# A change to a kernel

A Trainium2 kernel in raw Bass. Each change is traced through the code before it is run; then its result is given, and at the end why.

## The inputs

From the reference program:

~~~python
D_MODEL = 1024
BATCH = 1
SEQ = 256
DEPTH = 1
DEC_BATCH = 8
DEC_SEQ = 4
PAST_LEN = 2048
PAGE_SIZE = 128
N_META = 16
EPS = 1e-6
NEG_INF = -1e30
A_HEADS = 8
A_KV_HEADS = 2
A_HEAD_DIM = 64
A_GROUP = A_HEADS // A_KV_HEADS
WINDOW = 128
ATTN_BLOCK = 128
ROPE_THETA = 500000.0
ROPE_DIM = A_HEAD_DIM // 4
META_PAD = ATTN_BLOCK - N_META
B_HEADS = 4
B_KEY_DIM = 64
B_VAL_DIM = 128
GATE_RANK = 16
GATE_NORMALIZER = 16.0
GLA_CHUNK = 64
PEER_HEADS = 8
PEER_KEYS = 128
PEER_EXPERTS = PEER_KEYS * PEER_KEYS
PEER_QDIM = 128
PEER_HALF = PEER_QDIM // 2
PEER_TOPK = 16
PEER_BLOCK = 256
A_Q_WIDTH = A_HEADS * A_HEAD_DIM
A_KV_WIDTH = A_KV_HEADS * A_HEAD_DIM
B_QK_WIDTH = B_HEADS * B_KEY_DIM
B_V_WIDTH = B_HEADS * B_VAL_DIM
PROJ_SIZES = (A_Q_WIDTH, A_KV_WIDTH, A_KV_WIDTH, B_QK_WIDTH, B_QK_WIDTH, B_V_WIDTH, B_V_WIDTH, GATE_RANK, D_MODEL, D_MODEL)
PROJ_COLS = sum(PROJ_SIZES)
kernel_name = 'hybrid_swa_gla_peer_step'
_drawn_inputs = setup_inputs
def setup_inputs(seed: int = 0) -> dict:
    key = jax.random.key(seed)
    ks = jax.random.split(key, 21)
    def nrm(k, shape, scale):
        return jax.random.normal(k, shape, jnp.float32) * scale
    return {
        'x_prompt': nrm(ks[0], (BATCH, SEQ, D_MODEL), 1.0),
        'x_sample': nrm(ks[1], (DEC_BATCH, DEC_SEQ, D_MODEL), 1.0),
        'cache_k_window': nrm(ks[2], (DEPTH, DEC_BATCH, WINDOW, A_KV_HEADS, A_HEAD_DIM), 1.0),
        'cache_v_window': nrm(ks[3], (DEPTH, DEC_BATCH, WINDOW, A_KV_HEADS, A_HEAD_DIM), 1.0),
        'state_gla': nrm(ks[4], (DEPTH, DEC_BATCH, B_HEADS, B_KEY_DIM, B_VAL_DIM), 0.5),
        'meta_tokens': nrm(ks[5], (N_META, D_MODEL), 1.0),
        'g_norm_mix': 1.0 + nrm(ks[6], (DEPTH, D_MODEL), 0.05),
        'w_in': nrm(ks[7], (DEPTH, D_MODEL, PROJ_COLS), D_MODEL ** -0.5),
        'w_gate_up': nrm(ks[8], (DEPTH, GATE_RANK, B_QK_WIDTH), GATE_RANK ** -0.5),
        'b_gate': nrm(ks[9], (DEPTH, B_QK_WIDTH), 0.1),
        'attn_sinks': nrm(ks[10], (DEPTH, A_HEADS), 0.5),
        'g_gla_norm': 1.0 + nrm(ks[11], (DEPTH, B_VAL_DIM), 0.05),
        'w_branch_a': nrm(ks[12], (DEPTH, A_Q_WIDTH, D_MODEL), A_Q_WIDTH ** -0.5),
        'w_branch_b': nrm(ks[13], (DEPTH, B_V_WIDTH, D_MODEL), B_V_WIDTH ** -0.5),
        'w_out': nrm(ks[14], (DEPTH, D_MODEL, D_MODEL), D_MODEL ** -0.5),
        'g_norm_ffn': 1.0 + nrm(ks[15], (DEPTH, D_MODEL), 0.05),
        'w_peer_q': nrm(ks[16], (DEPTH, D_MODEL, PEER_HEADS * PEER_QDIM), D_MODEL ** -0.5),
        'peer_sub_keys': nrm(ks[17], (DEPTH, PEER_HEADS, 2, PEER_KEYS, PEER_HALF), PEER_HALF ** -0.5),
        'peer_u': nrm(ks[18], (DEPTH, PEER_EXPERTS, D_MODEL), D_MODEL ** -0.5),
        'peer_v': nrm(ks[19], (DEPTH, PEER_EXPERTS, D_MODEL), PEER_HEADS ** -0.5),
        'g_norm_final': 1.0 + nrm(ks[20], (D_MODEL,), 0.05),
    }
def setup_inputs(seed=0):
    import zlib
    import numpy as np
    out = dict(_drawn_inputs(seed))
    spreads = {}
    factors = {'attn_sinks': 8.0}
    for name, (base, spread) in spreads.items():
        noise = np.random.default_rng([zlib.crc32(name.encode()), seed]).standard_normal(out[name].shape)
        drawn = base * np.exp(spread * noise) if base else spread * noise
        out[name] = __import__('jax').numpy.asarray(drawn.astype(out[name].dtype))
    for name, factor in factors.items():
        out[name] = (out[name] * factor).astype(out[name].dtype)
    return out
~~~

## The kernel

This version passes the check below. Parts that the changes do not touch are left out, as marked.

~~~python
from contextlib import ExitStack
import numpy as np
import concourse.bass as bass
from concourse import mybir
F32 = mybir.dt.float32
F32R = mybir.dt.float32r
I32 = mybir.dt.int32
U32 = mybir.dt.uint32
ALU = mybir.AluOpType
ACT = mybir.ActivationFunctionType
AX_X = mybir.AxisListType.X
P = 128
D = 1024
KT = D // P
SEQ, META, DEC_B, DEC_T = 256, 16, 8, 4
SAMP = DEC_B * DEC_T
PAST, META_PAD, WINDOW = 2048, 112, 128
AH, AKV, AD = 8, 2, 64
AG = AH // AKV
ROPE = AD // 4
THETA = 500000.0
BH, BK, BV = 4, 64, 128
CHUNK = 64
RANK = 16
PH, PK, TOPK = 8, 128, 16
# ... lines 26 to 30 left out
A, B, C = 0, 1, 2
# ... lines 32 to 34 left out
NT = 304
NO = 288
AB = 256
# ... lines 38 to 49 left out
def shape_constants():
# ... lines 51 to 88 left out
    half = 8 * np.arange(8)[:, None] + np.arange(P)[None] // 16
    e8 = (q[:, :, None] % 64 == half).reshape(P, -1).astype(np.float32)
    return np.concatenate([c[k] for k in CST] + [e8], 1)
SECOND_GATES = (4, 5, 6, 7, 0, 1, 2, 3)
def psum_jobs():
    jobs = [("gvecT", "v")]
# ... lines 95 to 105 left out
    jobs += [(f"scB.{j}", "v") for j in range(AG)]
    jobs += [("spT0", "v"), ("spT1", "v"), ("ga2", "a"), ("spv0", "v"), ("spv1", "v"), ("soT0", "v"), ("soT1", "v"),
             ("ga3", "a")]
# ... lines 109 to 119 stand in the diff
DRAINS = {k: [n for n, e in JOBS if e == k] for k in "vax"}
ORDINAL = {n: i + 1 for e in "vax" for i, n in enumerate(DRAINS[e])}
# ... lines 122 to 130 left out
TILE_OF = (C, A, A, A, A, B, B, B, B)
NQ = N_UNITS * GROUPS
SUM_BANK = {C: 4, A: 6, B: 4}
# ... lines 134 to 145 left out
SHARED = [(8, 1)[q // GROUPS] if q < 2 * GROUPS else 2 for q in range(NQ)]
SPREADS = [q for q in range(NQ) if q % GROUPS % SHARED[q] == 0]
# ... lines 148 to 157 stand in the diff
    return n + 1 if n == 0 else n + 2
FINALS = [(C, (0,)), (A, (0, 1, 2, 3)), (B, (0, 1)), (B, (2, 3))]
FULL_AT = [GROUPS, 5 * GROUPS, NQ - 16, NQ]
def route_at(n):
    return 40 + 16 * (n - 2)
# ... lines 163 to 176 stand in the diff
for _n in range(2, N_UNITS):
    if _n > 2:
# ... lines 179 to 182 left out
WORK.sort(key=lambda w: w[2])
WORK_AT = {w[0]: i for i, w in enumerate(WORK)}
WORK_DRAINS = {e: [w[0] for w in WORK if w[1] == e] for e in "va"}
# ... lines 186 to 192 stand in the diff
PIECES = {w[0]: pieces_of(w[0], w[2]) for w in WORK}
def pieces_from(q):
# ... lines 195 to 197 left out
def hybrid_step(nc, x_prompt, x_sample, cache_k, cache_v, state_gla, meta_tokens, g_mix, w_in, w_gate_up, b_gate,
                sinks, g_gla, w_a, w_b, w_out, g_ffn, w_pq, sub_keys, peer_uv, g_final, cst_in,
                y_prompt, y_sample, nk_prompt, nv_prompt, ns_prompt, nk_sample, nv_sample, ns_sample):
    with ExitStack() as ctx:
        def row_bytes(shape):
            return -(-4 * int(np.prod(shape[1:])) // 32) * 32
        def place(at, *tensors):
            found = []
            for name, shape, *dt in tensors:
                found.append(nc.alloc_sbuf_tensor_at(name, shape, *(dt or [F32]), offset=at))
                at += row_bytes(shape)
            assert at <= SB_END, (tensors[-1], at)
            return found, at
        def sem(name):
            return ctx.enter_context(nc.semaphore(name))
        ps = ctx.enter_context(nc.psum_tensor("ps", [P, 8, 512], F32))
        (cst, x, hT, gvec, gT, stat, xqc, gq, gfq, cstat, fst, keys), at = place(
            SB_BASE, ("cst", [P, CST_COLS]), ("x", [P, 2, D]), ("hT", [P, KT, NT]), ("gvec", [19, P]), ("gT", [P, 19]),
            ("stat", [P, 4, 4]), ("xqc", [P, 256]), ("gq", [P, 256]), ("gfq", [P, 256]),
            ("cstat", [P, 4]), ("fst", [P, 3, 4, 4]), ("keys", [P, PH, P]))
        (junk,), _ = place(at - 4096, ("junk", [P, 4, 256]))
        e8raw = junk[:, :, :].rearrange("p a b -> p (a b)")
        yat_at = at
        (yaT, ybT, mT, ring), room_at = place(at, ("yaT", [P, AG, NO]), ("ybT", [P, BH, NO]), ("mT", [P, KT, AB]),
                                              ("ring", [P, RING, 4096]))
# ... lines 223 to 225 left out
        (hrow, xc), _ = place(l_end, ("hrow", [P, 3, D]), ("xc", [P, D]))
        (kcT, vc, kt, ket, qs, so, pss), h_at = place(
            g_at, ("kcT", [P, DEC_B, P]), ("vc", [P, DEC_B, P]), ("kt", [P, 2, NT]), ("ket", [P, 2, NT]),
            ("qs", [P, 2, P]), ("so", [P, 2, P]), ("pss", [P, 2, 160]))
        (qsz,), _ = place(g_at, ("qsz", [P, BH, DEC_B, SAMP]))
# ... lines 231 to 243 stand in the diff
                            ("st", 5120), ("vb", 6144), ("ke", 3072), ("vblk", 4096), ("eb", 2432), ("oss", 192),
                            ("mq", 2432), ("lrT", 1216), ("wgu", 1024)):
            marks[name] = at
            at += shape
        assert at == end, (at, end)
        (kc,), _ = place(marks["st"], ("kc", [P, DEC_B, P]))
# ... lines 250 to 263 stand in the diff
        (qp,), _ = place(marks["vb"] + 4096 + 2048, ("qp", [P, 2, P]))
        (e8, cand, pick, lists, idx, wT), at = place(
            at, ("e8", [P, 8, P], F32R), ("cand", [P, 2, TOPK * TOPK]), ("pick", [P, 2, TOPK, TOPK]),
            ("lists", [P, 4, 8, TOPK]), ("idx", [P, N_UNITS, GROUPS], I32), ("wT", [P, N_UNITS, GROUPS]))
        (wz_all, dots, acts, sv, si, sif, fv, fpos, fij, fijf, eij, rt, wsum), at = place(
            h_at + 16384, ("wz", [P, NS, 32]), ("dots", [P, NS]), ("acts", [P, 2, NS]), ("sv", [P, 2, 2, TOPK]),
            ("si", [P, 2, 2, TOPK], U32), ("sif", [P, 2, TOPK]), ("fv", [P, 2, TOPK]), ("fpos", [P, 2, TOPK], U32),
# ... lines 271 to 277 stand in the diff
        (uv2, uv3), _ = place(t_at[2], ("uv2", [P, 2 * D]), ("uv3", [P, 2 * D]))
        (hlb, uv4), _ = place(ring_at + 32768, ("hlb", [P, 2, D], F32R), ("uv4", [P, 2 * D]))
        (uv5, uv6), _ = place(t_at[0], ("uv5", [P, 2 * D]), ("uv6", [P, 2 * D]))
        (uv7,), _ = place(mt_at, ("uv7", [P, 2 * D]))
        (h2, hla), _ = place(t_at[1], ("h2", [P, 2, D]), ("hla", [P, 2, D], F32R))
        (gffn,), _ = place(yat_at, ("gffn", [P, D]))
# ... lines 284 to 290 left out
        def C_(name):
            at, w = CST_AT[name]
            return cst[:, at:at + w]
        ident = C_("ident")
# ... lines 295 to 300 left out
        quarters_landed, keys_landed, e8_landed, gffn_landed = (sem(k) for k in ("quarters_landed", "keys_landed",
                                                                                "e8_landed", "gffn_landed"))
        mixer_out = sem("mixer_out")
# ... lines 304 to 306 left out
        filled = sem("bank_filled")
        drained = {"v": sem("bank_drained_v"), "a": sem("bank_drained_a"), "x": sem("list_drained")}
        v_step = sem("v_step")
        a_step = sem("a_step")
        zeroed = sem("zeroed")
# ... lines 312 to 322 left out
        merged, c_merged, decayed = sem("merged"), sem("c_merged"), sem("decayed")
        x2_ready = sem("x2_ready")
# ... lines 325 to 331 stand in the diff
        work_drained = {"v": sem("work_drained_v"), "a": sem("work_drained_a")}
        spread, dotted, gelu_done, factored, wz_ready, combined = (sem(k) for k in (
            "spread", "dotted", "gelu_done", "factored", "wz_ready", "combined"))
        xq_ready, acc_read = sem("xq_ready"), sem("acc_read")
# ... lines 336 to 341 stand in the diff
            return ps[:, AT[job] % 8, :]
        def release(ins, job):
            ins.then_inc(drained[DRAINER[job]], 1)
        def need(eng, *names):
            for name in names:
                eng.wait_ge(drained[DRAINER[name]], ORDINAL[name])
# ... lines 348 to 352 left out
        def work_release(ins, job):
            ins.then_inc(work_drained[WORK[WORK_AT[job]][1]], 1)
        def work_need(eng, job):
            eng.wait_ge(work_drained[WORK[WORK_AT[job]][1]], WORK_ORDINAL[job])
# ... lines 357 to 361 left out
        def unit_dmas(unit):
# ... lines 363 to 374 left out
            at = dict(q=Q0, vb=VB0, gb=GB0, qkb=QB0, ga0=GA0, ga1=GA0 + 512, gr0=GR0, gr1=GR0 + 512)[unit]
            return [(full, w_in_v[:, :, at:at + 512])]
        landed_at, total = {}, [0] * 7
        for name, i, _ in UNITS:
# ... lines 379 to 384 left out
        def _(sp):
            for dst, src in ((gvec[0:8, :], g_mix[0].rearrange("(k p) -> k p", p=P)),
                             (gvec[8:16, :], g_ffn[0].rearrange("(k p) -> k p", p=P)),
                             (gvec[16:18, :], b_gate[0].rearrange("(k p) -> k p", p=P)), (gvec[18:19, :], g_gla)):
                sp.dma_start(dst, src).then_inc(gains_landed, 16)
            sp.dma_start(x[:, A, :], x_prompt[0, 0:128, :]).then_inc(x_in[A], 16)
            sp.dma_start(x[:, B, :], x_prompt[0, 128:256, :]).then_inc(x_in[B], 16)
            sp.dma_start(xc[0:SAMP, :], x_sample.rearrange("b t d -> (b t) d")).then_inc(x_in[C], 16)
            sp.dma_start(xc[SAMP:SAMP + META, :], meta_tokens).then_inc(x_in[C], 16)
# ... lines 394 to 401 stand in the diff
                    sp.wait_ge(mixer_out, 16 * 4)
                for dst, src in unit_dmas(unit):
                    sp.dma_start(dst, src).then_inc(unit_landed[i], 16)
                if unit == "ga0":
                    sp.wait_ge(roped, 3)
                    need(sp, "kv0", "kv1", "kv2")
                    for c0, prompt, sample in ((512, nk_prompt, nk_sample), (640, nv_prompt, nv_sample)):
                        sp.dma_start(prompt[0, 0].rearrange("s g d -> s (g d)"),
                                     qkv[:, B, c0:c0 + P]).then_inc(mixer_out, 16)
                        sp.dma_start(sample[0, :, WINDOW - DEC_T:WINDOW].rearrange("b t g d -> b t (g d)"),
                                     qkv[0:SAMP, C, c0:c0 + P]).then_inc(mixer_out, 16)
                if unit == "gb":
                    for c in range(4):
                        cols, lanes = slice(256 * c, 256 * c + 256), slice(32 * c, 32 * c + 32)
# ... lines 416 to 421 left out
                    sp.dma_start(keys[:, :, :].rearrange("n h (c d) -> n h c d", c=2),
                                 sub_keys[0].rearrange("h c n d -> n h c d")).then_inc(keys_landed, 16)
                if unit == "wq1":
                    sp.wait_ge(states_ready, 4 * 5)
                    for p in range(2):
                        sp.dma_start(ns_prompt[0, 0, 2 * p:2 * p + 2].rearrange("h d e -> (h d) e"),
                                     st[:, 4, p, :]).then_inc(mixer_out, 16)
                    need(sp, "us1.1")
                    for p in range(2):
                        sp.dma_start(ns_sample[0, :, 2 * p:2 * p + 2].rearrange("b h d e -> (h d) b e"),
                                     s0[:, p]).then_inc(mixer_out, 16)
                    sp.wait_ge(filled, AT["kk1"] + 1)
                    sp.dma_start(e8raw, cst_in[:, CST_COLS:CST_COLS + E8_COLS]).then_inc(e8_landed, 16)
            sp.dma_start(gffn[:, :], g_ffn[0:1, :].broadcast_to([P, D])).then_inc(gffn_landed, 16)
            for i, (t, parts) in enumerate(FINALS):
                sp.wait_ge(y_ready, i + 1)
                n, p0 = len(parts), parts[0]
                rows = y_sample.rearrange("b t d -> (b t) d") if t == C else y_prompt[0, 128 * t + 32 * p0:128 * t + 32 * (p0 + n)]
                for c in range(4):
                    cols, lanes = slice(256 * c, 256 * c + 256), slice(32 * c, 32 * c + 32)
                    sp.dma_start(rows[:, cols].rearrange("(q r) e -> r q e", q=n), xq[t][lanes, p0:p0 + n]
                                 ).then_inc(y_out[i], 16)
            sp.wait_ge(mixer_out, 16 * N_MIX_OUT)
            for i in range(len(FINALS)):
                sp.wait_ge(y_out[i], 16 * 4)
            sp.wait_ge(cache_copied, 16 * 2)
        @block.gpsimd
        def _(pool):
# ... lines 450 to 452 left out
            for dst, src in ((wgu[:, :], w_gate_up[0]),
                             (sinkb[:, :], sinks[0:1, :].broadcast_to([P, AH]))):
                pool.dma_start(dst, src).then_inc(small_landed, 16)
            for dst, src in ((kc[:, :, :], cache_k[0].rearrange("b s g d -> s b (g d)")),
# ... lines 457 to 459 left out
                pool.dma_start(dst, src).then_inc(cache_landed, 16)
# ... lines 461 to 464 left out
            for buf in (kz, qh, qs, qzs, pz, atm, ats):
                pool.memset(buf[:], 0.0).then_inc(zeroed, 1)
            pool.wait_ge(zeroed, 7)
            need(pool, "vb2")
            pool.wait_ge(cst_landed, 16)
            pool.wait_ge(filled, AT["spv1"] + 1)
            for m in range(BH):
# ... lines 472 to 478 stand in the diff
            pool.wait_ge(filled, AT["o1"] + 1)
            pool.memset(hlc[:, :].bitcast(F32), 0.0).then_inc(zeroed, 1)
            pool.wait_ge(c_normed, 1)
# ... lines 482 to 489 stand in the diff
                u, s = q // GROUPS, slot_of(q)
# ... lines 491 to 493 left out
                elif q == GROUPS + 16:
                    pool.wait_ge(listed, 3)
# ... lines 496 to 502 stand in the diff
                    pool.wait_ge(work_filled, WORK_AT["wB3"] + 1)
# ... lines 504 to 506 left out
                at = 16 * w + g
# ... lines 508 to 513 left out
        def _(pe):
            def open_(job):
                assert AT[job] == pe_at[0], (job, JOBS[pe_at[0]])
                pe_at[0] += 1
                if AT[job] >= 8:
                    need(pe, JOBS[AT[job] - 8][0])
                return ps[:, AT[job] % 8, :]
            pe_at = [0]
            def close(ins):
                ins.then_inc(filled, 1)
# ... lines 524 to 539 left out
            def turn_normed(t):
                pe.wait_ge(rows_normed, t + 1)
                r = ROWS[t]
                for half in range(2):
                    bank = open_(f"hT{t}.{half}").rearrange("p (k r) -> p k r", k=4)
                    for k in range(4):
                        c0 = (4 * half + k) * P
# ... lines 547 to 605 left out
            def second_gate(mt):
                unit_ready(pe, f"gr{mt // 4}")
                cols_of(f"gr{mt // 4}", f"gr{mt}", (mt % 4) * P, P, AB)
# ... lines 609 to 626 left out
            def branch(out, unit, mt, rows):
                w = slot(unit, 4)
                unit_ready(pe, unit)
                for j in range(4):
                    ins = pe.matmul(out, w[:, j, mt * P:mt * P + P], rows[:, j, 0:AB], start=(j == 0), stop=(j == 3))
                return ins
# ... lines 633 to 731 left out
            for h in range(BH):
                lanes = slice(SAMP * h, SAMP * h + SAMP)
                pe.matmul(bank[lanes, 0:BV], ats[:, h, :], vb[0:SAMP, C, h * BV:h * BV + BV], start=True, stop=False)
            for b in range(DEC_B):
                for h in range(BH):
                    lanes = slice(SAMP * h, SAMP * h + SAMP)
# ... lines 738 to 747 left out
            def sample_update(p):
                pe.wait_ge(decayed, 1)
                pe.wait_ge(vblk_ready, 2 * p + 2)
# ... lines 751 to 758 stand in the diff
                bank = open_(f"o{t}")
                need(pe, f"AT{t}")
# ... lines 761 to 769 left out
            def turn_read(t):
                bank = open_(f"ybT{t}").rearrange("p (j r) -> p j r", j=BH)
                need(pe, f"o{t}")
# ... lines 773 to 789 stand in the diff
            turn_read(A)
# ... lines 791 to 793 left out
            for m in range(2):
# ... lines 795 to 800 stand in the diff
            need(pe, "pqC")
# ... lines 802 to 823 stand in the diff
                for k in range(4):
# ... lines 825 to 833 left out
            def head_queries(bank, n):
                t, h0 = TILE_OF[n], 2 * ((n - 1) % 4)
# ... lines 836 to 841 left out
                for hh in range(2):
                    c0 = (h0 + hh) % 4 * P
# ... lines 844 to 847 left out
            def first_queries(bank, part):
# ... lines 849 to 852 left out
                for k in (2 * part, 2 * part + 1):
                    for hh in range(2):
                        ins = pe.matmul(bank[:, hh * P:hh * P + P], w[:, k, hh * P:hh * P + P],
                                        hT[:, k, COL[A]:COL[A] + P], start=(k == 0 and hh == 0), stop=True,
                                        skip_group_check=True)
# ... lines 858 to 871 stand in the diff
                q = SPREADS[k]
                t, g = TILE_OF[q // GROUPS], pick_of(q)[0]
                rows, v = (hlc[:, :], g % 4) if t == C else (hl[t][:, g // 8, :], g % 8)
# ... lines 875 to 889 left out
            def combine(q):
# ... lines 891 to 901 left out
                bank, c0 = SUM_BANK[t] + part // 2, part % 2 * 256
# ... lines 903 to 907 left out
            def out_quarter(out, t, i, part):
# ... lines 909 to 911 left out
                for k in range(4 * part, 4 * part + 4):
                    c0 = i % 2 * 256
# ... lines 914 to 916 left out
            def turn_rows(out, t, half):
                pe.wait_ge(rows_normed, 4 + t)
                bank = out.rearrange("p (k r) -> p k r", k=4)
                for k in range(4):
                    c0 = (4 * half + k) * P
                    ins = pe.transpose(bank[:, k, :], h2[:, t, c0:c0 + P], ident)
                return ins
            def turn_quarter(out, i):
                work_need(pe, f"wA{i}")
                for m in range(2):
                    c0 = 256 * i + m * P
# ... lines 928 to 978 left out
        def _(act):
            def drains(job):
                assert DRAINS["a"][a_at[0]] == job, (job, DRAINS["a"][a_at[0]])
                a_at[0] += 1
                return take(act, job)
            a_at, spare = [0], mT[:, 0:4, 0:256]
            def copy(out, in_, job):
                release(act.activation(out, in_, ACT.Copy), job)
# ... lines 987 to 990 left out
            def squares(t):
# ... lines 992 to 995 left out
                act.activation(spare[0:r], xrow[t][0:r, :].rearrange("p (a b) -> p a b", a=4), ACT.Square,
                               scale=D ** -0.5, accum_out=stat[0:r, t, 0:1]).then_inc(ssq_done, 1)
# ... lines 998 to 1043 left out
            def keep_gate(mt):
                copy(mT[:, mt, :], drains(f"ga{mt}")[:, 0:AB], f"ga{mt}")
            def quarter_gate(n, job):
                release(act.activation(sgq[:, n, :], drains(job)[:, 0:256], ACT.Sigmoid), job)
# ... lines 1048 to 1075 left out
            keep_gate(3)
            turn(B)
# ... lines 1078 to 1100 stand in the diff
                rms(oss[:, t, 2, :], oss[:, t, 0, :]).then_inc(o_root, 1)
            act.wait_ge(x2_ready, 1)
            act.activation(sgq[:, 0, :], xqc[:, :], ACT.Square, scale=D ** -0.5, accum_out=cstat[:, 0:1]
                           ).then_inc(c_ssq, 1)
            release(rms(cstat[:, 2:3], drains("sqC")[:, 0:1]), "sqC")
            def keep_second(mt):
                job = f"gr{mt}"
                release(act.activation(sgb[:, mt, :], drains(job)[:, 0:AB], ACT.Sigmoid), job)
            need(act, "ybT1")
            keep_second(SECOND_GATES[0])
# ... lines 1111 to 1117 stand in the diff
                for c in range(4):
                    ins = act.activation(hlc[64 * half:64 * half + 32, 256 * c:256 * c + 256],
                                         part[32 * c:32 * c + 32, :].bitcast(F32), ACT.Copy)
            ins.then_inc(h2_split, 1)
            def list_exp(n):
                act.wait_ge(fv_ready, lists_made(n))
                scale = stat[:, A, 3:4] if TILE_OF[n] == A else 1.0
                act.activation(rt[:, 2:4], rt[:, 2:4], ACT.Exp, scale=scale).then_inc(w_exp, 1)
# ... lines 1126 to 1130 left out
            def high_rows(t):
# ... lines 1132 to 1134 left out
                for half in range(2):
                    act.activation(hl[t][:, half, :], h2[:, t, :], ACT.Copy).then_inc(h2_high, 1)
# ... lines 1137 to 1140 left out
            def quarter_squares(i):
                work_need(act, f"wA{i}")
# ... lines 1143 to 1150 stand in the diff
            def weigh(q):
                u, s = q // GROUPS, q % NS
                g, w = pick_of(q)
                at = 16 * w + g
# ... lines 1155 to 1168 left out
                act.activation(wz[s], C_("slots")[:, 32 * (g % 4):32 * (g % 4) + 32], ACT.Copy,
                               scale=acts[:, 1, s:s + 1]).then_inc(wz_ready, 1)
            def keep_work(job):
# ... lines 1172 to 1176 left out
                if job[0] == "t":
                    for m in range(2):
                        k = 2 * n + m
                        ins = act.activation(hT[:, k, COL[A]:COL[A] + P], bank[:, m * P:m * P + P], ACT.Copy,
                                             scale=gT[:, 8 + k:9 + k])
# ... lines 1182 to 1242 left out
        def _(dve):
# ... lines 1244 to 1248 left out
            def drains(job):
                assert DRAINS["v"][v_at[0]] == job, (job, DRAINS["v"][v_at[0]])
                v_at[0] += 1
                return take(dve, job)
# ... lines 1253 to 1378 left out
            for b in range(DEC_B):
                c0 = (b % 4) * 32
# ... lines 1381 to 1403 left out
            for grp in range(2):
                job = f"spT{grp}"
                bank = drains(job)
                for b in range(4):
                    c0 = b * 32
# ... lines 1409 to 1414 left out
            for grp in range(2):
                job = f"soT{grp}"
                bank = drains(job)
                for g in range(AKV):
                    lanes = slice(g * AD, g * AD + AD)
                    c0 = 256 + grp * 16
                    out = yaT[lanes, :, c0:c0 + 16].rearrange("p j (b t) -> p j b t", t=DEC_T)
                    src = bank[lanes, 0:P].rearrange("p (b h t) -> p h b t", b=4, h=AH)[:, 4 * g:4 * g + 4]
# ... lines 1423 to 1425 left out
            for h in range(BH):
                src = qh[:, h, 256:288].unsqueeze(1).broadcast_to([P, DEC_B, SAMP])
                ins = dve.tensor_tensor(qsz[:, h], src, C_("batch").rearrange("p (b i) -> p b i", b=DEC_B), ALU.mult)
            ins.then_inc(qsz_ready, 1)
            for t in ORDER:
                job, r = f"AT{t}", OUTS[t]
                bank = drains(job)[0:r, 0:BH * r].rearrange("p (h i) -> p h i", h=BH)
# ... lines 1433 to 1435 left out
            last = [288 + META - 1, CHUNK - 1, 2 * CHUNK - 1, 3 * CHUNK - 1, 4 * CHUNK - 1]
            for n in range(5):
# ... lines 1438 to 1441 left out
                for p in range(2):
                    for hh in range(2):
                        lanes = slice(hh * BK, hh * BK + BK)
                        src = bank[lanes, p * 256 + hh * BV:p * 256 + hh * BV + BV]
# ... lines 1446 to 1456 left out
                dve.engine_nop().then_inc(states_ready, 1)
            job = "o2"
            bank = drains(job)
# ... lines 1460 to 1469 stand in the diff
            need(dve, "cga")
            job = "cza"
# ... lines 1472 to 1475 left out
            need(dve, "cgr")
# ... lines 1477 to 1482 stand in the diff
                    job = f"us{p}.{i}"
                    bank = drains(job).rearrange("p (b e) -> p b e", b=4)
                    part = s0[:, p, 4 * i:4 * i + 4, :]
                    release(dve.tensor_tensor(part, part, bank, ALU.add), job)
            def keep_read(t):
# ... lines 1488 to 1491 left out
                rows = yb[:, t, :].rearrange("r (h e) -> r h e", h=BH)
                release(dve.tensor_tensor(rows, bank.rearrange("r (h e) -> r h e", h=BH),
                                          oss[:, t, 3, :].unsqueeze(2).broadcast_to([P, BH, BV]), ALU.mult), job)
            def gate_read(t):
# ... lines 1496 to 1507 stand in the diff
            dve.wait_ge(quarters_landed, 16 * 12)
            release(dve.tensor_tensor(xqc[:, :], xqc[:, :], bank[:, 0:256], ALU.add), job)
            need(dve, job)
            dve.engine_nop().then_inc(x2_ready, 1)
            need(dve, "sqC")
# ... lines 1513 to 1532 stand in the diff
                if side == "a":
                    return dve.tensor_tensor(mT[:, m, :], bank[:, 0:AB], mT[:, m, :], ALU.mult)
                return dve.tensor_tensor(sgb[:, m, :], bank[:, 0:AB], sgb[:, m, :], ALU.mult)
            def merge_end(m):
                dve.tensor_tensor(mT[:, m, :], mT[:, m, :], sgb[:, m, :], ALU.add).then_inc(merged, 1)
# ... lines 1538 to 1652 left out
            def take_list(n, bank):
                dve.tensor_copy(idx[:, n, :], bank[:, 0:32]).then_inc(listed, 1)
                return dve.tensor_copy(wT[:, n, :], bank[:, 32:64])
            need(dve, "psC")
            for step in range(14):
                route_step(0, step)
            ins = take_list(0, drains_list())
            release(ins, "list0")
# ... lines 1661 to 1672 stand in the diff
                return dve.tensor_copy(wT[:, 1, cols], bank[:, 16:32])
            def dot(q):
# ... lines 1675 to 1677 left out
                half = half_of(SPREAD_OF[q])
                rows = ps[:, half:half + 2, :]
                u = uv[slot_of(q)][:, 0:D].rearrange("p (a b) -> p a b", a=2)
                dve.tensor_tensor_reduce(u, rows, u, 1.0, 0.0, ALU.mult, ALU.add, dots[:, s:s + 1]).then_inc(dotted, 1)
            def drain_work(job, q):
# ... lines 1683 to 1688 left out
                elif job[0] == "w":
# ... lines 1690 to 1692 left out
                    if n == 3:
                        work_need(dve, job)
                        dve.engine_nop().then_inc(x2_ready, 1)
                elif job[0] == "l":
# ... lines 1697 to 1701 left out
                    dve.engine_nop().then_inc(weights_listed, 1)
# ... lines 1703 to 1791 left out
~~~

## The check

Each version is built for the chip and then run in the instruction-level simulator with its race detector on. The run must end, and the outputs must be finite and agree with the reference within bounds. A version can fail by a data race, a semaphore race, a deadlock, NaN or inf, wrong values, a read of memory that it has not written, or a refusal by the build. The simulator fills memory that was never written with NaN and refuses most reads of bytes that still belong to an earlier tile. The race detector takes semaphore waits and drains, with what follows from them, as order. Queue order serves between TensorE's matmuls and transposes, except in the row-tile case below; on another engine it does not order a compute instruction's write after an earlier compute instruction's read, whatever the distance. It also counts as data races, when nothing orders them, two engines on one PSUM bank and 32-partition quadrant, reads included; two matmuls from different row tiles of one tiling mode into one bank and quadrant; and two Pool instructions in which different Q7 cores both read or both write the same 16 partitions, the cores being counted from each operand's start partition. A wait on an engine's compute instruction covers its earlier compute instructions. Most reads of SBUF or PSUM bytes last written under another tensor's name are refused, padding included.

## Change 1, to the kernel above

~~~diff
--- before.py
+++ after.py
@@ -109,11 +109,11 @@
     jobs += [(f"pTB.{i}", "a") for i in range(4)] + [("ga4", "a"), ("pvB", "a")]
     jobs += [(f"keT{t}", "a") for t in ORDER] + [(f"AT{t}", "v") for t in ORDER] + [("ga5", "a")]
     jobs += [(f"up{n}", "v") for n in range(5)] + [("ga6", "a"), ("ga7", "a"), ("o2", "v"), ("cgr", "a"), ("ybT2", "v")]
-    jobs += [("cza", "v"), ("czb", "v"), ("us0.0", "v"), ("us0.1", "v"), ("o0", "v"), ("mTq", "v"), ("us1.0", "v"),
-             ("us1.1", "v"), ("o1", "v"), ("woC", "v"), ("sqC", "a"), ("ybT0", "v"), ("ybT1", "v"), ("hTC", "v"), ("gr4", "a"), ("pqC", "a"), ("pqTC", "a"),
-             ("kk0", "v"), ("kk1", "v"), ("gr5", "a"), ("psC", "a")]
-    jobs += [(f"gr{m}", "a") for m in SECOND_GATES[2:7]] + [("list0", "x"), (f"gr{SECOND_GATES[7]}", "a"),
-                                                           ("za0", "v"), ("zb0", "v")]
+    jobs += [("cza", "v"), ("czb", "v"), ("o0", "v"), ("mTq", "a"), ("o1", "v"), ("woC", "v"), ("us0.0", "v"),
+             ("us0.1", "v"), ("sqC", "a"), ("ybT0", "v"), ("ybT1", "v"), ("hTC", "v"), (f"gr{SECOND_GATES[0]}", "a"),
+             ("us1.0", "v"), ("us1.1", "v"), ("kk0", "v"), ("kk1", "v"), ("pqC", "a"), ("pqTC", "a"), ("psC", "a")]
+    jobs += [(f"gr{m}", "a") for m in SECOND_GATES[1:6]] + [("list0", "x")]
+    jobs += [(f"gr{m}", "a") for m in SECOND_GATES[6:8]]
     return jobs
 JOBS = psum_jobs()
 AT = {name: i for i, (name, _) in enumerate(JOBS)}
@@ -148,10 +148,10 @@
 SPREAD_OF = [sum(p <= q for p in SPREADS) - 1 for q in range(NQ)]
 HALF_ROUTE = (((0, 1, 2, 3), (4, 5, 6, 7), (8, 9, 10, 11), (12,)),
               ((0, 1), (2, 3), (4, 5, 6), (7, 8, 9), (10, 11), (12,)))
-ROUTE_FROM = (19, 31)
+ROUTE_FROM = (20, 31)
 FIRST_ROUTE = {ROUTE_FROM[w] + i: (w, steps) for w in range(2) for i, steps in enumerate(HALF_ROUTE[w])}
-QUARTER_AT = (13, 15, 16, 17)
-NORM_AT, HIGH_AT, LOW_AT = (23, 56), (24, 66), (26, 74)
+QUARTER_AT = (14, 16, 17, 18)
+NORM_AT, HIGH_AT, LOW_AT = (24, 56), (25, 66), (27, 74)
 def half_of(k):
     return 0 if SPREADS[k] < GROUPS else 2 * ((k + 1) % 2)
 def lists_made(n):
@@ -163,14 +163,14 @@
 def steps_at(n, q):
     return (q - route_at(n),) if 0 <= q - route_at(n) < 14 else ()
 WORK = []
-MERGES = [f"z{_s}{_m}" for _s in "ab" for _m in range(1, KT)]
-MERGE_AT = (-1, -1, 0, 1, 2, 3, 3, 4, 5, 6, 7, 7, 8, 9)
+MERGES = [f"z{_s}{_m}" for _s in "ab" for _m in range(KT)]
+MERGE_AT = (-1, -1, 0, 1, 2, 3, 3, 4, 5, 6, 7, 7, 8, 9, 10, 11)
 for _i, _z in enumerate(MERGES):
     WORK += [(_z, "v", MERGE_AT[_i], MERGE_AT[_i] + (1 if _z == "zb7" else 2), (5, 6, 7, 2)[_i % 4])]
-WORK += [("wA0", "v", 11, 12, 5), ("wA1", "v", 13, 14, 6), ("wA2", "v", 14, 15, 7), ("wA3", "v", 16, 16, 5),
-         ("tA0", "a", 13, 14, 2), ("tA1", "a", 15, 16, 2), ("tA2", "a", 15, 16, 6), ("tA3", "a", 16, 16, 2),
-         ("pq1", "a", 17, 17, 3), ("ps1", "a", 17, 17, 7), ("la1", "v", 22, 22, 2), ("lb1", "v", 36, 36, 5)]
-for _i, (_q, _b) in enumerate(((19, 5), (21, 7), (24, 6), (26, 5))):
+WORK += [("wA0", "v", 12, 13, 5), ("wA1", "v", 14, 15, 6), ("wA2", "v", 15, 16, 7), ("wA3", "v", 17, 17, 5),
+         ("tA0", "a", 14, 15, 2), ("tA1", "a", 16, 17, 2), ("tA2", "a", 16, 17, 6), ("tA3", "a", 17, 17, 2),
+         ("pq1", "a", 18, 18, 3), ("ps1", "a", 18, 18, 7), ("la1", "v", 23, 23, 2), ("lb1", "v", 36, 36, 5)]
+for _i, (_q, _b) in enumerate(((20, 5), (22, 7), (25, 6), (27, 5))):
     WORK += [(f"wB{_i}", "v", _q, _q + (1 if _i == 1 else 2), _b)]
 WORK += [("hB0", "a", 57, 57, 5), ("hB1", "a", 58, 58, 4), ("pq2", "a", 33, 34, 5), ("ps2", "a", 37, 38, 5),
          ("fq0", "a", 36, 37, 4)]
@@ -186,7 +186,7 @@
 WORK_ORDINAL = {n: i + 1 for e in "va" for i, n in enumerate(WORK_DRAINS[e])}
 def pieces_of(job, last):
     if job == "pq1":
-        return 14, 16, 17, 17
+        return 15, 17, 18, 18
     if job in ("wA0", "wA2"):
         return last, last
     return (last - 1, last) if job[0] == "w" else (last,)
@@ -231,13 +231,12 @@
         (qzs, pz, pnT, qh, atm), at = place(
             h_at, ("qzs", [P, DEC_B, P]), ("pz", [P, 2, 4 * P]), ("pnT", [SAMP, 2, P]), ("qh", [P, BH, NT]),
             ("atm", [P, 2, BH, P]))
-        (osq,), _ = place(h_at, ("osq", [P, 2 * BH, BV]))
         (ropet,), _ = place(h_at - 1280, ("ropet", [P, 10, 2 * ROPE]))
         (ats, kTs, sinkb, sinkr, sinkt, soft, softs, gate, yb, ybq, s0, st, vb, ke, vblk, eb, oss, _, lrT, wgu), end = place(
             at, ("ats", [SAMP, BH, SAMP]), ("kTs", [P, SAMP]), ("sinkb", [P, AH]), ("sinkr", [P, 1]),
             ("sinkt", [P, AH]), ("soft", [P, 6, AH]), ("softs", [P, 6, 2]), ("gate", [P, BH, NO]), ("yb", [P, 2, 512]),
             ("ybq", [P, BV]), ("s0", [P, 2, DEC_B, BV]), ("st", [P, 5, 2, BV]), ("vb", [P, 3, 512]),
-            ("ke", [P, 3, 2, P]), ("vblk", [SAMP, DEC_B, BV]), ("eb", [P, 2, NT]), ("oss", [P, 3, 4, BH]),
+            ("ke", [P, 3, 2, P]), ("vblk", [P, DEC_B, BV]), ("eb", [P, 2, NT]), ("oss", [P, 3, 4, BH]),
             ("spent", [P, 2, NT]), ("lrT", [RANK, NT]), ("wgu", [RANK, 256]))
         marks = {}
         for name, shape in (("ats", 512), ("small", 128 + 32 * 3 + 192 + 64), ("gate", 4608), ("yb", 4608), ("s0", 8192),
@@ -250,14 +249,15 @@
         (bcum,), _ = place(marks["mq"], ("bcum", [P, 2, NT]))
         (mq, mTc), _ = place(marks["mq"], ("mq", [P, 256]), ("mTc", [P, KT, SAMP]))
         (sgq,), _ = place(marks["lrT"], ("sgq", [P, 2, 256]))
-        (vblk1,), _ = place(h_at + 4096, ("vblk1", [SAMP, DEC_B, BV]))
-        vblks = (vblk, vblk1)
+        vblks = (vblk[0:SAMP], vblk[64:64 + SAMP])
         vbT = sm[:, 0:5, :].rearrange("p h k -> p (h k)")[:, 0:BH * NT].rearrange("p (h n) -> p h n", h=BH)
         xrow = (x[:, 0, :], x[:, 1, :], xc[:, :])
         t_at = [room_at, l_end, g_at, h_at]
         (sgb,), _ = place(marks["gate"], ("sgb", [P, KT, AB]))
-        (kbd, sc), at = place(marks["s0"], ("kbd", [P, PH, 2 * PK]), ("sc", [P, 2, 2, 2 * PK]))
-        assert at <= marks["vb"]
+        (sc,), at = place(marks["s0"], ("sc", [P, 2, 2, 2 * PK]))
+        assert at <= marks["st"]
+        (keysT,), at = place(marks["st"], ("keysT", [P, PH, PK]))
+        assert at <= marks["st"] + 4096
         (hlc, hiq, loq, qpc, pqc), at = place(
             marks["vb"], ("hlc", [P, D], F32R), ("hiq", [P, 256], F32R), ("loq", [P, 256], F32R),
             ("qpc", [P, 2, P]), ("pqc", [P, 256]))
@@ -271,7 +271,8 @@
             ("fij", [P, 2, TOPK], U32), ("fijf", [P, 2, TOPK]), ("eij", [P, 2, TOPK]), ("rt", [P, 4, TOPK]),
             ("wsum", [P, 2, 2]))
         assert at <= marks["gate"], (at, marks["gate"])
-        (htc, h2q), _ = place(marks["eb"] - 1024, ("htc", [P, KT, SAMP]), ("h2q", [P, 256]))
+        (htc,), _ = place(marks["mq"], ("htc", [P, KT, SAMP]))
+        (h2q,), _ = place(marks["eb"], ("h2q", [P, 256]))
         tslots = [nc.alloc_sbuf_tensor_at(f"tslot{i}", [P, 4096], F32, offset=t) for i, t in enumerate(t_at)]
         wz = [wz_all[:, s, :] for s in range(NS)]
         (uv0, uv1), _ = place(ring_at + 16384, ("uv0", [P, 2 * D]), ("uv1", [P, 2 * D]))
@@ -325,7 +326,7 @@
         c_ssq, c_normed, c_high, c_low = (sem(k) for k in ("c_ssq", "c_normed", "c_high", "c_low"))
         h2_high, h2_split = sem("h2_high"), sem("h2_split")
         e8_ready = sem("e8_ready")
-        kbd_ready = sem("kbd_ready")
+        keys_turned = sem("keys_turned")
         fv_ready, w_exp, routed = sem("fv_ready"), sem("w_exp"), sem("routed")
         listed, weights_listed = sem("listed"), sem("weights_listed")
         work_filled = sem("work_filled")
@@ -336,6 +337,7 @@
         pool_turn = sem("pool_turn")
         fin_ssq, y_ready = sem("fin_ssq"), sem("y_ready")
         quarter_ssq, scale_ready = sem("quarter_ssq"), sem("scale_ready")
+        half_scored = sem("half_scored")
         N_SMALL_IN, N_CACHE_IN, N_MIX_OUT = 2, 4, 8
         def take(eng, job):
             eng.wait_ge(filled, AT[job] + 1)
@@ -394,8 +396,6 @@
             for unit, i, last in UNITS:
                 if last in WORK_AT:
                     sp.wait_ge(work_filled, WORK_AT[last] + 1)
-                elif last == "o1":
-                    need(sp, "o1")
                 elif last:
                     sp.wait_ge(filled, AT[last] + 1)
                 if unit == "wa":
@@ -472,7 +472,7 @@
                 if m == 2:
                     pool.wait_ge(filled, AT["us0.1"] + 1)
                 src = vb[0:SAMP, C, m * BV:m * BV + BV].unsqueeze(1).broadcast_to([SAMP, DEC_B, BV])
-                pool.tensor_tensor(vblks[m % 2][:, :, :], src,
+                pool.tensor_tensor(vblks[m % 2], src,
                                    C_("batch_rows")[0:SAMP].unsqueeze(2).broadcast_to([SAMP, DEC_B, BV]), ALU.mult
                                    ).then_inc(vblk_ready, 1)
             pool.wait_ge(vblk_ready, BH)
@@ -482,8 +482,6 @@
             pool.tensor_copy(hiq[:, :], h2q[:, :]).then_inc(c_high, 1)
             pool.wait_ge(c_high, 1)
             pool.tensor_tensor(loq[:, :], h2q[:, :], hiq[:, :].bitcast(F32), ALU.subtract).then_inc(c_low, 1)
-            pool.wait_ge(mixer_out, 16 * N_MIX_OUT)
-            pool.memset(kbd[:, :, :], 0.0).then_inc(zeroed, 1)
             pool.wait_ge(e8_landed, 16)
             pool.tensor_copy(e8[:, :, :].rearrange("p v m -> p (v m)"), e8raw).then_inc(e8_ready, 1)
             def gather(q):
@@ -496,7 +494,7 @@
                 elif q % GROUPS == 0:
                     pool.wait_ge(listed, lists_made(u))
                 if q == 0:
-                    pool.wait_ge(filled, AT["gr2"] + 1)
+                    pool.wait_ge(filled, AT["woC"] + 1)
                 if q == 2:
                     pool.wait_ge(filled, AT["gr3"] + 1)
                 if q == WIDER:
@@ -751,8 +749,8 @@
                 for i in range(2):
                     bank = open_(f"us{p}.{i}")
                     for hh in range(2):
-                        lanes = slice(BK * hh, BK * hh + BK)
-                        ins = pe.matmul(bank[lanes, :], ke[0:SAMP, C, p, lanes], vblks[hh][:, 4 * i:4 * i + 4, :],
+                        lanes, rows = slice(BK * hh, BK * hh + BK), slice(64 * hh, 64 * hh + SAMP)
+                        ins = pe.matmul(bank[lanes, :], ke[rows, C, p, lanes], vblks[hh][:, 4 * i:4 * i + 4, :],
                                         start=True, stop=True)
                     close(ins)
             def read_states(t):
@@ -773,17 +771,16 @@
                 for h in range(BH):
                     ins = pe.transpose(bank[:, h, :], yb[:, t, h * BV:h * BV + BV], ident)
                 close(ins)
-            sample_update(0)
             read_states(A)
             bank = open_("mTq")
             pe.wait_ge(c_merged, 1)
             for m in range(2):
                 ins = pe.transpose(bank[:, m * P:m * P + P], mq[:, m * P:m * P + P], ident)
             close(ins)
-            sample_update(1)
             read_states(B)
             need(pe, "mTq")
             quarters_of("wo", "woC", mTc)
+            sample_update(0)
             bank = open_("sqC")
             pe.wait_ge(c_ssq, 1)
             close(pe.matmul(bank[:, 0:1], C_("quad"), cstat[:, 0:1], start=True, stop=True))
@@ -795,6 +792,13 @@
                 ins = pe.transpose(bank[:, m * P:m * P + P], h2q[:, m * P:m * P + P], ident)
             close(ins)
             second_gate(SECOND_GATES[0])
+            sample_update(1)
+            pe.wait_ge(keys_landed, 16)
+            for i in range(2):
+                bank = open_(f"kk{i}").rearrange("p (h n) -> p h n", h=4)
+                for h in range(4):
+                    ins = pe.transpose(bank[:, h, :], keys[:, 4 * i + h, :], ident)
+                close(ins)
             need(pe, "hTC")
             quarters_of("wq", "pqC", htc)
             bank = open_("pqTC")
@@ -802,22 +806,22 @@
             for b in range(2):
                 ins = pe.transpose(bank[:, b * P:b * P + P], pqc[:, b * P:b * P + P], ident)
             close(ins)
-            pe.wait_ge(keys_landed, 16)
-            for i in range(2):
-                bank = open_(f"kk{i}").rearrange("p (h n) -> p h n", h=4)
-                for h in range(4):
-                    ins = pe.transpose(bank[:, h, :], keys[:, 4 * i + h, :], ident)
-                close(ins)
-            second_gate(SECOND_GATES[1])
             bank = open_("psC")
             need(pe, "pqTC")
-            pe.wait_ge(kbd_ready, 1)
-            for b in range(2):
-                for c in range(4):
-                    ins = pe.matmul(bank[32 * c:32 * c + 32, 256 * b:256 * b + 256], qpc[:, b, 32 * c:32 * c + 32],
-                                    kbd[:, 2 * c + b, :], start=True, stop=True)
+            pe.wait_ge(keys_turned, 1)
+            for half in range(2):
+                lanes = slice(64 * half, 64 * half + 64)
+                if half:
+                    pe.wait_ge(half_scored, 1)
+                for b in range(2):
+                    c0 = 256 * b + PK * half
+                    for c in range(4):
+                        ins = pe.matmul(bank[32 * c:32 * c + 32, c0:c0 + PK], qpc[lanes, b, 32 * c:32 * c + 32],
+                                        keysT[lanes, 2 * c + b, :], start=True, stop=True)
+                if half == 0:
+                    ins.then_inc(half_scored, 1)
             close(ins)
-            for mt in SECOND_GATES[2:7]:
+            for mt in SECOND_GATES[1:6]:
                 second_gate(mt)
             def spread_lists(bank, n):
                 pe.wait_ge(routed, lists_made(n))
@@ -858,14 +862,20 @@
                 return ins
             def head_scores(bank, n):
                 h0 = 2 * ((n - 1) % 4)
-                for hh in range(2):
-                    ins = pe.matmul(bank[:, hh * 256:hh * 256 + 256], qp[:, hh, :], kbd[:, h0 + hh, :],
-                                    start=True, stop=True)
+                for half in range(2):
+                    lanes = slice(64 * half, 64 * half + 64)
+                    if half:
+                        pe.wait_ge(half_scored, n + 1)
+                    for hh in range(2):
+                        k0 = 256 * hh + PK * half
+                        ins = pe.matmul(bank[:, k0:k0 + PK], qp[lanes, hh, :], keysT[lanes, h0 + hh, :],
+                                        start=True, stop=True)
+                    if half == 0:
+                        ins.then_inc(half_scored, 1)
                 return ins
             close(spread_lists(open_("list0"), 0))
-            second_gate(SECOND_GATES[7])
-            close(branch(open_("za0")[:, 0:AB], "wa", 0, yaT))
-            close(branch(open_("zb0")[:, 0:AB], "wb", 0, ybT))
+            for mt in SECOND_GATES[6:8]:
+                second_gate(mt)
             need(pe, *(DRAINS[e][-1] for e in "vax"))
             pe.wait_ge(e8_ready, 1)
             def spread_rows(k):
@@ -1078,23 +1088,27 @@
             for t in ORDER:
                 job, r = f"keT{t}", ROWS[t]
                 bank = drains(job).rearrange("p (c d) -> p c d", c=4)
+                if t == C:
+                    act.activation(ke[64:64 + SAMP, C], bank[0:SAMP, 0:2, :], ACT.Copy)
                 copy(ke[0:r, t], bank[0:r, 0:2, :], job)
             for mt in range(5, KT):
                 keep_gate(mt)
             load_sqrt()
             bank = take(act, "o2")
-            act.activation(osq[:, 0, :], bank[:, 0:BV], ACT.Square, scale=BV ** -0.5,
+            act.activation(ybq[:, :], bank[:, 0:BV], ACT.Square, scale=BV ** -0.5,
                            accum_out=oss[:, C, 0, 0:1]).then_inc(o_squared, 1)
             act.wait_ge(o_squared, 1)
             rms(oss[:, C, 2, 0:1], oss[:, C, 0, 0:1]).then_inc(o_root, 1)
             quarter_gate(1, "cgr")
             need(act, "ga7")
             act.activation(mT[:, :, :], mT[:, :, :], ACT.Sigmoid).then_inc(first_gate_ready, 1)
+            bank = drains("mTq")[:, 0:256].rearrange("p (m c r) -> p c m r", m=2, c=4)
+            copy(mTc[:, :, :].rearrange("p (c m) r -> p c m r", m=2), bank, "mTq")
             for t in (A, B):
                 bank = take(act, f"o{t}")
                 act.wait_ge(o_squared, t + 1)
                 for h in range(BH):
-                    ins = act.activation(osq[:, BH * t + h, :], bank[:, h * BV:h * BV + BV], ACT.Square,
+                    ins = act.activation(sgq[:, h // 2, h % 2 * BV:h % 2 * BV + BV], bank[:, h * BV:h * BV + BV], ACT.Square,
                                          scale=BV ** -0.5, accum_out=oss[:, t, 0, h:h + 1])
                 ins.then_inc(o_squared, 1)
                 act.wait_ge(o_squared, t + 2)
@@ -1111,7 +1125,7 @@
             need(act, "us1.1")
             copy(pqc[:, :], drains("pqC")[:, 0:256], "pqC")
             copy(qpc[:, :, :].rearrange("p b r -> p (b r)"), drains("pqTC")[:, 0:256], "pqTC")
-            keep_second(SECOND_GATES[1])
+            act.wait_ge(mixer_out, 16 * N_MIX_OUT)
             copy(sc[:, 0].rearrange("r h n -> r (h n)"), drains("psC"), "psC")
             act.wait_ge(c_low, 1)
             for half, part in enumerate((hiq, loq)):
@@ -1143,8 +1157,8 @@
                 cols = slice(256 * i, 256 * i + 256)
                 act.activation(h2[:, A, cols], x[:, A, cols], ACT.Square, scale=D ** -0.5,
                                accum_out=fst[:, A, 1, i:i + 1]).then_inc(quarter_ssq, 1)
-            keep_second(SECOND_GATES[2])
-            keep_second(SECOND_GATES[3])
+            for mt in SECOND_GATES[1:4]:
+                keep_second(mt)
             list_exp(0)
             for mt in SECOND_GATES[4:]:
                 keep_second(mt)
@@ -1460,10 +1474,6 @@
             dve.wait_ge(o_root, 1)
             link(dve.reciprocal(oss[:, C, 3, 0:1], oss[:, C, 2, 0:1]))
             release(dve.tensor_scalar(ybq[:, :], bank[:, 0:BV], oss[:, C, 3, 0:1], None, ALU.mult), job)
-            for p in range(2):
-                decay = eb[:, p, 256:288].rearrange("p (b t) -> p b t", t=DEC_T)[:, :, DEC_T - 1:DEC_T]
-                ins = dve.tensor_tensor(s0[:, p], s0[:, p], decay.broadcast_to([P, DEC_B, BV]), ALU.mult)
-            ins.then_inc(decayed, 1)
             job = "ybT2"
             bank = drains(job)[:, 0:P].rearrange("p (j r) -> p j r", j=BH)
             release(dve.tensor_tensor(ybT[:, :, 256:NO], bank, gate[:, :, 256:NO], ALU.mult), job)
@@ -1477,6 +1487,10 @@
             release(dve.tensor_tensor(sgq[:, 1, :], bank[:, 0:256], sgq[:, 1, :], ALU.mult), job)
             need(dve, job)
             dve.tensor_tensor(mq[:, :], mq[:, :], sgq[:, 1, :], ALU.add).then_inc(c_merged, 1)
+            for p in range(2):
+                decay = eb[:, p, 256:288].rearrange("p (b t) -> p b t", t=DEC_T)[:, :, DEC_T - 1:DEC_T]
+                ins = dve.tensor_tensor(s0[:, p], s0[:, p], decay.broadcast_to([P, DEC_B, BV]), ALU.mult)
+            ins.then_inc(decayed, 1)
             dve.wait_ge(decayed, 1)
             def sample_state(p):
                 for i in range(2):
@@ -1496,12 +1510,7 @@
                 job, cols = f"ybT{t}", slice(COL[t], COL[t] + P)
                 bank = drains(job).rearrange("p (j r) -> p j r", j=BH)
                 release(dve.tensor_tensor(ybT[:, :, cols], bank, gate[:, :, cols], ALU.mult), job)
-            sample_state(0)
             keep_read(A)
-            job = "mTq"
-            bank = drains(job)[:, 0:256].rearrange("p (m c r) -> p c m r", m=2, c=4)
-            release(dve.tensor_copy(mTc[:, :, :].rearrange("p (c m) r -> p c m r", m=2), bank), job)
-            sample_state(1)
             keep_read(B)
             job = "woC"
             bank = drains(job)
@@ -1513,20 +1522,19 @@
             link(dve.reciprocal(cstat[:, 3:4], cstat[:, 2:3]))
             dve.scalar_tensor_tensor(out=h2q[:, :], in0=xqc[:, :], scalar=cstat[:, 3:4], in1=gq[:, :], op0=ALU.mult,
                                      op1=ALU.mult).then_inc(c_normed, 1)
+            sample_state(0)
             gate_read(A)
             gate_read(B)
             job = "hTC"
             bank = drains(job)[:, 0:256].rearrange("p (m c r) -> p c m r", m=2, c=4)
             release(dve.tensor_copy(htc[:, :, :].rearrange("p (c m) r -> p c m r", m=2), bank), job)
-            dve.wait_ge(zeroed, 9)
+            sample_state(1)
             for i in range(2):
                 job = f"kk{i}"
                 bank = drains(job).rearrange("p (h n) -> p h n", h=4)
-                dve.tensor_copy(kbd[0:64, 4 * i:4 * i + 4, 0:PK], bank[0:64])
-                ins = dve.tensor_copy(kbd[64:P, 4 * i:4 * i + 4, PK:2 * PK], bank[64:P])
-                release(ins, job)
+                release(dve.tensor_copy(keysT[:, 4 * i:4 * i + 4, :], bank), job)
             need(dve, "kk1")
-            dve.engine_nop().then_inc(kbd_ready, 1)
+            dve.engine_nop().then_inc(keys_turned, 1)
             def merge(bank, side, m):
                 if side == "b":
                     need(dve, f"gr{m}")
@@ -1661,12 +1669,6 @@
             need(dve, "list0")
             dve.engine_nop().then_inc(weights_listed, 1)
             dve.wait_ge(first_gate_ready, 1)
-            for m in range(1):
-                for side in "ab":
-                    job = f"z{side}{m}"
-                    release(merge(drains(job), side, m), job)
-                need(dve, job)
-                merge_end(m)
             def take_half(w, bank):
                 cols = slice(16 * w, 16 * w + 16)
                 dve.tensor_copy(idx[:, 1, cols], bank[:, 0:16]).then_inc(listed, 1)
~~~

### Trace

**1. Hunks in order.**
- JOBS: us0 and us1 move later, kk moves before pqC, gr5 moves after psC, gr2 moves after list0. mTq moves to ScalarE, and za0/zb0 leave.
- ROUTE_FROM, QUARTER_AT, NORM/HIGH/LOW and WORK shift by one; MERGES grows to 16; pq1 pieces shift.
- osq goes; vblk becomes 128 partitions; vblk1 goes.
- kbd goes; sc sits at s0; keysT sits at st; htc moves to mq; h2q is named at eb.
- kbd_ready becomes keys_turned; half_scored is new; SP loses its special o1 wait.
- Pool writes vblk halves, loses the mixer_out wait and kbd memset, and gather 0 waits for woC.
- PE: us matmuls use rows 64 up for hh=1; scores are split in halves.
- ScalarE: second ke copy, ybq and sgq as scratch, mTq drain, mixer_out wait.
- VectorE: decay moves after c_merged, drains are reordered, `dve.wait_ge(zeroed, 9)` goes, the z0 loop goes.

**2. Do drain orders match JOBS?** Numbering from cza=0: o0 2, mTq 3, o1 4, woC 5, us0 6-7, sqC 8, ybT0/1 9-10, hTC 11, gr4 12, us1 13-14, kk 15-16, pqC 17, pqTC 18, psC 19, gr5,6,7,0,1 20-24, list0 25, gr2,gr3 26-27.
PE opens them in that order. VectorE goes o0, o1, woC, us0, ybT, hTC, us1, kk. ScalarE goes mTq, sqC, gr4, pqC, pqTC, psC, then gr5,6,7 and gr0..3. All agree.

**3. Is there a wait cycle?** VectorE needs sqC before it drains us0. PE fills us0 without that drain, since job 6 needs only job -2 drained, and sqC (8) needs cza.
mTq on ScalarE needs c_merged, which VectorE raises before `keep_read(A)`. ScalarE's wait for mixer_out 128 needs us1.1 drained, and VectorE drains it without psC. SP's kk1 wait is now met earlier. UNITS is left out; the printed lines show no cycle.

**4. us matmuls.** SAMP is 32. hh=0 uses rows 0-31 and writes partitions 0-63; hh=1 uses rows 64-95 and writes 64-127. The row tiles differ, but so do the quadrants.
Rows 64-95 of ke are written by `ke[64:64 + SAMP, C]`, ahead of the copy that releases keT. vblk rows 64-95 come from Pool at m=1 and 3. Each Pool pair has cores 0 and 1 reading partitions 0-31, writing 0-31 and then 64-95, so no two cores share a block. m=2 waits for us0.1.

**5. Scores.** Two row tiles write the same bank and quadrants. `half_scored` is raised by the last matmul of half 0 and awaited before half 1: value 1 for psC, then n+1 for n=1 and up. Completion in program order makes one increment enough, as the Trainium skill's TensorE page states. Each half has its own 128 columns, and nothing accumulates.

**6. keysT and sc.** keysT takes 8·128·4 = 4096 bytes, covering st[:,0:4]; the ns_prompt DMA reads st[:,4], bytes 4096-5119. PE read the earlier states by o1, before kk0. sc lies over s0[:,0], and ScalarE's wait for 128 = 16·8 covers the ns_sample read. Both close.

**7. Scratch.** ybq is written by ScalarE, then by VectorE after o_root. sgq as scratch follows mTq, hence c_merged, so VectorE's reads of sgq are finished. Tile B waits o_squared 2 before rewriting it. Dropping osq and vblk1 from h_at leaves PE as the visible late reader there, so `filled` o1 serves.

**8. WORK banks.** Bank reuse runs (5,6,7,2): i=0 drains at 1 and i=4 fills at 2; i=5 drains at 5 and i=9 fills at 6; i=11 drains at 9 and i=15 fills at 11. wA0 fills at 12 while zb7 drains at 12. A same-step dependence already exists for wA3 and tA3. In unit 0 spreads fall at 0, 8, 16, 24, so step 12 needs no new spread.
Gather 0 needs the list as well, and list0 follows gr1 on PE, so the earlier `filled` value frees little by itself.

**9. What did the removed Pool wait and memset order?** Offsets from marks["vb"]: ke 6144, vblk 9216, eb 13312, oss 15744, mq 15936.
hlc, hiq, loq, qpc and pqc end at 8192. There e8 starts (4096 bytes), then cand at 12288-14335, pick at 14336-16383, and lists from 16384.
h2q at eb is 13312-14335. That is exactly `cand[:, 1]`.
Who reads h2q? PE for hTC, and Pool in
`pool.tensor_copy(hiq[:, :], h2q[:, :]).then_inc(c_high, 1)` and
`pool.tensor_tensor(loq[:, :], h2q[:, :], ...).then_inc(c_low, 1)`.
Who writes those bytes next? VectorE, through cand, in `route_step(0, step)` after `need(dve, "psC")`.

**10. What orders Pool's reads before that write?** Before the change, the kbd memset followed loq on Pool and raised zeroed to 9. VectorE's `dve.wait_ge(zeroed, 9)` therefore covered the loq read. Both lines are gone.
The waits left are these:
- ScalarE reads `act.wait_ge(c_low, 1)` only after its psC copy, so psC drained says nothing of c_low.
- PE's psC waits on pqTC, keys_turned and half_scored; none comes from Pool.
- us1 uses vblk_ready 4, raised before c_normed on Pool.
- mixer_out comes from SP's DMAs, behind us1.1 and states.
- e8_ready comes after loq, but PE waits for it only after list0.
- kk takes keys_landed, also SP.

VectorE's own c_normed precedes the Pool reads, so it gives the wrong direction.

**11. Could a later wait catch it?** `list_exp(0)` on ScalarE sits behind c_low, but it waits for fv_ready, which by its name follows the choice made from cand. The body of route_step is left out. For the race, it need only write cand for the second head before any wait that leads back to c_low. psC carries two heads in each partition (`sc[:, 0]` as r h n), and cand has two rows to match, so both rows are expected in route 0.

**12. Remaining places.** e8 overwrites ke C and vblk only after kk1, which follows us1 on PE. htc at mq is written after hTC, later than mTq's read of mq. qpc and pqc cover ke A and B, not C. The decay reads eb[:,0,256:288] at bytes 1024-1151, outside h2q. These close.

**13. Weighing.** The schedule, banks and row tiles close on printed lines. One order has been lost: Pool's reads of h2q against VectorE's writes of cand on the same bytes. In time Pool is probably finished well before, so values would likely be right, but a detector that follows semaphores should report the pair. The forecast is a data race; the remaining doubt is the unseen body of route_step.

Verdict before the run: it fails with a data race (chance of passing: 22 in 100).

### Result

The version failed with a data race.

~~~text
RaceCondition: Single-core race (core 0)
WRITE(cand_122) without proper synchronization with prior op READ(h2q_141) which is Pool instruction #29, but this WRITE is only synchronized with Pool instructions through #26.
Prior Instruction I-294 :  PL TensorTensor wait:S[c_high]>=1 out=[dt.float32r@loq_117_set:[[256, 128], [1, 256]]] in=[dt.float32@h2q_141_set:[[256, 128], [1, 256]], dt.float32@hiq_116_set:[[256, 128], [1, 256]]] op=AluOpType.subtract  update:S[c_low]++1
Current Instruction I-8150 : DVE TensorTensor out=[dt.float32@cand_122_set+256:[[512, 128], [1, 256]]] in=[dt.float32@sv_130_set+32:[[64, 128], [1, 16], [0, 16]], dt.float32@sv_130_set+48:[[64, 128], [0, 16], [1, 16]]] op=AluOpType.add  update:S[v_step]++1
~~~

## Trying a fix

Steps 9 to 11 found this fault. READ(h2q_141) by Pool #29 is the loq subtract I-294, which raises c_low; WRITE(cand_122+256) is VectorE's I-8150 on the second head. VectorE's order reaches only Pool #26. The repair owes a c_low wait before route_step(0, step) alone, since earlier VectorE work leaves h2q's bytes untouched.

~~~diff
--- before.py
+++ after.py
@@ -1663,4 +1663,5 @@
                 return dve.tensor_copy(wT[:, n, :], bank[:, 32:64])
             need(dve, "psC")
+            dve.wait_ge(c_low, 1)
             for step in range(14):
                 route_step(0, step)
~~~

The wait for c_low at 1 covers the loq subtract and Pool's earlier hiq copy, so every Pool read of h2q precedes the cand writes. Pool reaches c_low after c_normed, which VectorE raises much earlier, so no cycle arises and no count changes. The mixer_out order lost with the memset returns through psC on ScalarE. A second race in left-out work steps, or in the shifted schedule and its bank use, remains the main risk; passing is likelier than not. Chance of passing: 77 in 100.

The patched version passed the check.

The run confirms that the one added wait closes the race, with no second fault; the patched version was not run on a chip. It cures the fault and keeps every part of the change, giving up only VectorE's freedom to start list 0 before Pool's subtraction. "earlier VectorE work leaves h2q's bytes untouched" is too wide: VectorE itself writes `h2q` before raising `c_normed`.

## Why change 1 failed

By the check's rule, only semaphore waits and drains order one engine's write after another engine's read, and a wait on a compute instruction covers that engine's earlier compute instructions. Before the change, `pool.memset(kbd[:, :, :], 0.0).then_inc(zeroed, 1)` followed the subtraction, and `dve.wait_ge(zeroed, 9)` covered both. A chip could be harmed too: the Trainium skill's architecture page calls unsynchronized concurrent access a real hazard. How likely that timing is on a chip was not measured.

The trace in hindsight. Steps 9 and 10 decided it, and both recount correctly. Step 1's "shift by one" is too wide: the second entries of `ROUTE_FROM`, `NORM_AT`, `HIGH_AT` and `LOW_AT` stay, as do `lb1` and the jobs from `hB0` on that are printed. Step 11 rested on the left-out body of `route_step`; the message settles that doubt. Step 3 left the cycle question partly to the left-out UNITS; the patched version passes with only one wait added, so the check found no deadlock or second fault. Step 7's claim about the readers at `h_at` also leaned on left-out lines. The remark in step 13 that Pool is probably finished well before is a guess, not run.

To carry over. When a change deletes a buffer together with its fill and the wait on that fill, list every earlier read and write on the filling engine that the wait also covered. Then check that each later access that conflicts with one of them on the same bytes, under whatever buffer name, is still ordered after it in some other way.
